# Final RMS norm tail: who squares and sums the last tiles, order of the statistics matmul and last transposes, early table load and early mean-square read

A Trainium2 kernel in raw Bass, reviewed for correctness before it was run.

## The reference

~~~python
import jax, jax.numpy as jnp
from jax import lax
import numpy as np
D_MODEL = 1024
BATCH = 1
SEQ = 256
DEPTH = 2
DEC_BATCH = 8
DEC_SEQ = 1
PAST_LEN = 2048
PAGE_SIZE = 128
D_CONV = D_MODEL // 2
CONV_W = 3
RET_HEADS = 4
RET_DK = 128
RET_DV = 128
D_RET = RET_HEADS * RET_DK
RET_CHUNK = 128
ROPE_BASE = 10000.0
D_FF = 3584
N_EXPERTS = 8
TOP_K = 2
D_EXPERT = 3584
D_PLE = 256
EPS = 1e-6
N_IN = 3 * D_CONV + 4 * D_RET + 2 * D_MODEL
N_DENSE = (DEPTH + 1) // 2
N_MOE = DEPTH // 2
kernel_name = "hybrid_conv_retention_moe_decoder_step"
def rms_norm(x, g):
    x32 = x.astype(jnp.float32)
    y = x32 * lax.rsqrt(jnp.mean(x32 * x32, axis=-1, keepdims=True) + EPS) * g.astype(jnp.float32)
    return y.astype(x.dtype)
def rope(x, pos):
    half = x.shape[-1] // 2
    inv = ROPE_BASE ** (-jnp.arange(half, dtype=jnp.float32) / half)
    ang = pos[:, None] * inv[None, :]
    cos = jnp.cos(ang)[None, :, None, :]
    sin = jnp.sin(ang)[None, :, None, :]
    x1, x2 = x[..., :half], x[..., half:]
    return jnp.concatenate([x1 * cos - x2 * sin, x2 * cos + x1 * sin], axis=-1)
def short_conv(u, buf, w):
    T = u.shape[1]
    full = jnp.concatenate([buf.astype(u.dtype), u], axis=1)
    y = w[0] * full[:, 0:T]
    for j in range(1, CONV_W):
        y = y + w[j] * full[:, j:j + T]
    return y, full[:, T:]
def retention_chunk(q, k, v, state, log_gamma):
    L = q.shape[1]
    idx = jnp.arange(L, dtype=jnp.float32)
    diff = idx[:, None] - idx[None, :]
    mask = diff >= 0
    decay = jnp.where(mask[None], jnp.exp(jnp.where(mask, diff, 0.0)[None] * log_gamma[:, None, None]), 0.0)
    scores = jnp.einsum('blhd,bmhd->bhlm', q, k) * decay[None]
    intra = jnp.einsum('bhlm,bmhe->blhe', scores, v)
    q_dec = jnp.exp((idx + 1.0)[:, None] * log_gamma[None, :])
    inter = jnp.einsum('blhd,bhde->blhe', q, state) * q_dec[None, :, :, None]
    k_dec = jnp.exp((L - 1.0 - idx)[:, None] * log_gamma[None, :])
    new_state = jnp.exp(L * log_gamma)[None, :, None, None] * state + jnp.einsum(
        'blhd,blhe->bhde', k * k_dec[None, :, :, None], v)
    return intra + inter, new_state
def retention(q, k, v, state, log_gamma):
    b, T, h, dk = q.shape
    dv = v.shape[-1]
    chunk = RET_CHUNK if T % RET_CHUNK == 0 else T
    n = T // chunk
    if n == 1:
        return retention_chunk(q, k, v, state, log_gamma)
    to_chunks = lambda a: a.reshape(b, n, chunk, h, a.shape[-1]).transpose(1, 0, 2, 3, 4)
    def step(s, inp):
        qc, kc, vc = inp
        o, s2 = retention_chunk(qc, kc, vc, s, log_gamma)
        return s2, o
    s_final, o = lax.scan(step, state, (to_chunks(q), to_chunks(k), to_chunks(v)))
    return o.transpose(1, 0, 2, 3, 4).reshape(b, T, h, dv), s_final
def swiglu(h, w_gu, w_down):
    g, u = jnp.split(h @ w_gu, 2, axis=-1)
    return (jax.nn.silu(g) * u) @ w_down
def moe(h, w_router, w_gu, w_down):
    logits = (h @ w_router).astype(jnp.float32)
    top_v, top_i = lax.top_k(logits, TOP_K)
    top_w = jax.nn.softmax(top_v, axis=-1)
    gates = jnp.sum(jax.nn.one_hot(top_i, N_EXPERTS, dtype=jnp.float32) * top_w[..., None], axis=-2)
    gates = gates.astype(h.dtype)
    out = jnp.zeros_like(h)
    for e in range(N_EXPERTS):
        out = out + gates[:, e:e + 1] * swiglu(h, w_gu[e], w_down[e])
    return out
def mixer(xn, conv_buf, ret_state, pos, w_in, conv_w, w_conv_out, w_ret_out, w_o, log_gamma):
    b, T, _ = xn.shape
    z = xn @ w_in
    cuts = [D_CONV, 2 * D_CONV, 3 * D_CONV,
            3 * D_CONV + D_RET, 3 * D_CONV + 2 * D_RET, 3 * D_CONV + 3 * D_RET, 3 * D_CONV + 4 * D_RET,
            3 * D_CONV + 4 * D_RET + D_MODEL]
    cb, cc, ch, q, k, v, g, ga, gr = jnp.split(z, cuts, axis=-1)
    conv_out, new_buf = short_conv(cc * ch, conv_buf, conv_w)
    a = (cb * conv_out) @ w_conv_out
    q = rope(q.reshape(b, T, RET_HEADS, RET_DK).astype(jnp.float32), pos)
    k = rope(k.reshape(b, T, RET_HEADS, RET_DK).astype(jnp.float32), pos) * (RET_DK ** -0.5)
    v = v.reshape(b, T, RET_HEADS, RET_DV).astype(jnp.float32)
    o, new_state = retention(q, k, v, ret_state.astype(jnp.float32), log_gamma)
    mu = jnp.mean(o, axis=-1, keepdims=True)
    var = jnp.mean(jnp.square(o - mu), axis=-1, keepdims=True)
    o = ((o - mu) * lax.rsqrt(var + EPS)).reshape(b, T, RET_HEADS * RET_DV)
    r = (jax.nn.silu(g.astype(jnp.float32)) * o).astype(xn.dtype) @ w_ret_out
    m = jax.nn.sigmoid(ga) * a + jax.nn.sigmoid(gr) * r
    return m @ w_o, new_buf, new_state
def trunk(x, p, conv_bufs, ret_states, pos0, weights):
    (norm_mix_g, w_in, conv_w, w_conv_out, w_ret_out, w_o, norm_ffn_g,
     w_dense_gu, w_dense_down, w_router, w_exp_gu, w_exp_down,
     norm_ple_g, w_ple, w_ple_gate, norm_final_g) = weights
    b, T, D = x.shape
    pos = pos0 + jnp.arange(T, dtype=jnp.float32)
    log_gamma = jnp.log(1.0 - 2.0 ** (-5.0 - jnp.arange(RET_HEADS, dtype=jnp.float32)))
    new_bufs, new_states = [], []
    for i in range(DEPTH):
        mix, nb, ns = mixer(rms_norm(x, norm_mix_g[i]), conv_bufs[i], ret_states[i], pos,
                            w_in[i], conv_w[i], w_conv_out[i], w_ret_out[i], w_o[i], log_gamma)
        new_bufs.append(nb)
        new_states.append(ns)
        x = x + mix
        hn = rms_norm(x, norm_ffn_g[i])
        if i % 2 == 0:
            f = swiglu(hn, w_dense_gu[i // 2], w_dense_down[i // 2])
        else:
            f = moe(hn.reshape(b * T, D), w_router[i // 2], w_exp_gu[i // 2],
                    w_exp_down[i // 2]).reshape(b, T, D)
        x = x + f
        gate = jax.nn.sigmoid(rms_norm(x, norm_ple_g[i]) @ w_ple_gate[i])
        x = x + gate * (p[i] @ w_ple[i])
    return rms_norm(x, norm_final_g), jnp.stack(new_bufs), jnp.stack(new_states)
def setup_inputs(seed: int = 0) -> dict:
    key = jax.random.key(seed)
    ks = jax.random.split(key, 32)
    f32 = jnp.float32
    nrm = lambda k, shape, scale: jax.random.normal(k, shape, f32) * scale
    gain = lambda k, shape: 1.0 + 0.02 * jax.random.normal(k, shape, f32)
    return {
        "x_prompt": nrm(ks[0], (BATCH, SEQ, D_MODEL), 1.0),
        "x_sample": nrm(ks[1], (DEC_BATCH, DEC_SEQ, D_MODEL), 1.0),
        "state_conv": nrm(ks[2], (DEPTH, DEC_BATCH, CONV_W - 1, D_CONV), 1.0),
        "state_ret": nrm(ks[3], (DEPTH, DEC_BATCH, RET_HEADS, RET_DK, RET_DV), 0.1),
        "p_prompt": nrm(ks[4], (DEPTH, BATCH, SEQ, D_PLE), 1.0),
        "p_sample": nrm(ks[5], (DEPTH, DEC_BATCH, DEC_SEQ, D_PLE), 1.0),
        "norm_mix_g": gain(ks[6], (DEPTH, D_MODEL)),
        "w_in": nrm(ks[7], (DEPTH, D_MODEL, N_IN), D_MODEL ** -0.5),
        "conv_w": nrm(ks[8], (DEPTH, CONV_W, D_CONV), CONV_W ** -0.5),
        "w_conv_out": nrm(ks[9], (DEPTH, D_CONV, D_MODEL), D_CONV ** -0.5),
        "w_ret_out": nrm(ks[10], (DEPTH, RET_HEADS * RET_DV, D_MODEL), (RET_HEADS * RET_DV) ** -0.5),
        "w_o": nrm(ks[11], (DEPTH, D_MODEL, D_MODEL), D_MODEL ** -0.5),
        "norm_ffn_g": gain(ks[12], (DEPTH, D_MODEL)),
        "w_dense_gu": nrm(ks[13], (N_DENSE, D_MODEL, 2 * D_FF), D_MODEL ** -0.5),
        "w_dense_down": nrm(ks[14], (N_DENSE, D_FF, D_MODEL), D_FF ** -0.5),
        "w_router": nrm(ks[15], (N_MOE, D_MODEL, N_EXPERTS), D_MODEL ** -0.5),
        "w_exp_gu": nrm(ks[16], (N_MOE, N_EXPERTS, D_MODEL, 2 * D_EXPERT), D_MODEL ** -0.5),
        "w_exp_down": nrm(ks[17], (N_MOE, N_EXPERTS, D_EXPERT, D_MODEL), D_EXPERT ** -0.5),
        "norm_ple_g": gain(ks[18], (DEPTH, D_MODEL)),
        "w_ple": nrm(ks[19], (DEPTH, D_PLE, D_MODEL), D_PLE ** -0.5),
        "w_ple_gate": nrm(ks[20], (DEPTH, D_MODEL, D_MODEL), D_MODEL ** -0.5),
        "norm_final_g": gain(ks[21], (D_MODEL,)),
    }
def reference(x_prompt, x_sample, state_conv, state_ret, p_prompt, p_sample,
              norm_mix_g, w_in, conv_w, w_conv_out, w_ret_out, w_o, norm_ffn_g,
              w_dense_gu, w_dense_down, w_router, w_exp_gu, w_exp_down,
              norm_ple_g, w_ple, w_ple_gate, norm_final_g):
    weights = (norm_mix_g, w_in, conv_w, w_conv_out, w_ret_out, w_o, norm_ffn_g,
               w_dense_gu, w_dense_down, w_router, w_exp_gu, w_exp_down,
               norm_ple_g, w_ple, w_ple_gate, norm_final_g)
    b = x_prompt.shape[0]
    zero_conv = jnp.zeros((DEPTH, b, CONV_W - 1, D_CONV), x_prompt.dtype)
    zero_ret = jnp.zeros((DEPTH, b, RET_HEADS, RET_DK, RET_DV), jnp.float32)
    y_prompt, conv_prompt, ret_prompt = trunk(x_prompt, p_prompt, zero_conv, zero_ret, 0.0, weights)
    y_sample, conv_sample, ret_sample = trunk(x_sample, p_sample, state_conv, state_ret,
                                              float(PAST_LEN), weights)
    return (y_prompt, y_sample, conv_prompt, ret_prompt, conv_sample, ret_sample)
_drawn_inputs = setup_inputs
def setup_inputs(seed=0):
    import zlib
    import numpy as np
    out = dict(_drawn_inputs(seed))
    spreads = {}
    factors = {'norm_ple_g': 5.186, 'norm_final_g': 2.73}
    for name, (base, spread) in spreads.items():
        noise = np.random.default_rng([zlib.crc32(name.encode()), seed]).standard_normal(out[name].shape)
        drawn = base * np.exp(spread * noise) if base else spread * noise
        out[name] = __import__('jax').numpy.asarray(drawn.astype(out[name].dtype))
    for name, factor in factors.items():
        out[name] = (out[name] * factor).astype(out[name].dtype)
    return out
~~~

## The kernel before

This version passed the check below.

Parts that the change does not touch are left out, as marked.

~~~python
import numpy as np
import concourse.bass as bass
from concourse import mybir
from contextlib import ExitStack
D = 1024
SEQ = 256
NB = 8
T = SEQ + NB
KT = D // 128
DC = 512
NH = 4
DK = 128
DR = NH * DK
DFF = 3584
NE = 8
DEPTH = 2
CW = 3
EPS = 1e-6
PAST = 2048
TT = 88
CH = 2048
RAW, CAST = 6, 3
AHEAD = 2
RING = 3
LINE = 128
C_ID, C_ONE, C_CENT = 0, 128, 256
C_COS, C_SIN = 384, 384 + T
C_DEC = C_SIN + T
C_KD = C_DEC + NH * SEQ
C_EYE24 = C_KD + NH * 2
C_M1, C_M2 = C_EYE24 + 8, C_EYE24 + 9
C_IOTA = C_EYE24 + 10
C_TRI = C_IOTA + 128
C_ROW = C_TRI + TT
C_SLOT = C_ROW + 3
NCONST = C_SLOT + 1
NSMALL = 80 + DEPTH * 64 + 64
GAMMA = [1.0 - 2.0 ** (-5.0 - h) for h in range(NH)]
def constants():
# ... lines 40 to 60 left out
    c[:24, C_EYE24:C_EYE24 + 8] = np.tile(np.eye(8), (3, 1))
# ... lines 62 to 80 left out
CB = chunk_bases()
MOE_CHUNKS = 42
MOE_TURNS = MOE_CHUNKS // RAW
SLOTS = 10
ITEMS = 3 * NE
# ... lines 86 to 97 left out
TB = tile_bases()
NORM_OF = {("in", 0): 0, ("ffn", 0): 1, ("ple", 0): 2, ("in", 1): 3, ("ffn", 1): 4, ("ple", 1): 5}
GAIN = {0: 0, 3: 8, 1: 16, 4: 24, 2: 32, 5: 40, 6: 48}
CONVW = 56
def program(nc, A, O):
    F32, F32R, I32, U32 = mybir.dt.float32, mybir.dt.float32r, mybir.dt.int32, mybir.dt.uint32
    ALU, ACT = mybir.AluOpType, mybir.ActivationFunctionType
    ds = bass.ds
    es = ExitStack()
    with es:
        def sb(name, shape, dt=F32):
            return es.enter_context(nc.sbuf_tensor(name, shape, dt))
        def sem(name):
            return es.enter_context(nc.semaphore(name))
# ... lines 112 to 131 left out
        FR = 28 * T
# ... lines 133 to 141 left out
        PS = es.enter_context(nc.psum_tensor("PS", [128, 8, 512], F32))
# ... lines 143 to 182 left out
        FIN_AT = (0, 128, T - 128)
        FIN_BANK = ((3, 4), (5, 6), (7, 0))
        LAST_BANK = (5, 6, 2, 3, 4, 5, 6, 2)
        PG_BANK = (0, 1, 2, 4, 5, 6, 1, 2)
        PW1 = TB[1]["pw"]
        PW_BANK = ((PW1 - 3) % RING, (PW1 - 2) % RING)
        TOKL_BANK = (5, 6, (PW1 - 1) % RING)
        TOKENS = [(t, h) for h in range(2) for t in range(3)]
# ... lines 191 to 203 left out
        NROW = 3 * TT + 128
        hrow = nc.dram_tensor("normed_rows", (3 * TT, D), F32, kind="Internal").ap()
        yrow = nc.dram_tensor("expert_rows", (NROW, D), F32, kind="Internal").ap()
# ... lines 207 to 290 left out
        SQR = {0: 0, 3: 8, 5: 16, 6: 24}
        scrt = scr[:, :].rearrange("p (t c) -> p t c", c=T)
        def sq_tile(norm, j):
            return (pgt if norm in (0, 5) else scrt)[:, j, :]
        def xg_tile(j):
# ... lines 296 to 308 left out
        IN_BANK = {TB[0]["in"] + 3: 4, TB[0]["in"] + 4: 5, TB[0]["in"] + 5: 6}
# ... lines 310 to 313 left out
        FREE_AFTER = {PG0 + 3 + i: None for i in range(4)}
# ... lines 315 to 442 left out
                sp.wait_ge(out_left, i + 1)
                sp.wait_ge(out_right, i + 1)
                sp.dma_start(O["y_prompt"][0, 128 * i:128 * i + 128, :], xtok[:, i, :]).then_inc(out_sent, 16)
            sp.wait_ge(out_sent, 48)
        @block.gpsimd
        def _(pool):
            n_chain = [0]
            def link(ins):
                n_chain[0] += 1
                ins.then_inc(pool_chain, 1)
                pool.wait_ge(pool_chain, n_chain[0])
            def squares(norm):
                tiles = KT
                for j in range(tiles):
                    pool.wait_ge(*x_at(norm, j))
                    if j == 0:
                        pool.wait_ge(stat_ready, turn_of(norm))
                        link(pool.tensor_tensor(sacc[:, :], x[:, 0, :], x[:, 0, :], ALU.mult))
                    else:
                        link(pool.tensor_tensor(sq[:, :], x[:, j, :], x[:, j, :], ALU.mult))
                        ins = pool.tensor_tensor(sacc[:, :], sacc[:, :], sq[:, :], ALU.add)
                        if j == tiles - 1:
                            ins.then_inc(sq_ready, 1)
                            pool.wait_ge(sq_ready, norm + 1)
                        else:
                            link(ins)
            def sums(norm):
                tiles = {0: 4, 6: 6}.get(norm, KT)
                for j in range(1, tiles):
                    pool.wait_ge(sqr_done, SQR[norm] + j + 1)
                    if j == 1 and norm > 0:
                        pool.wait_ge(stat_ready, turn_of(norm))
                    first = sq_tile(norm, 0) if j == 1 else sacc[:, :]
                    ins = pool.tensor_tensor(sacc[:, :], first, sq_tile(norm, j), ALU.add)
                    if j == tiles - 1:
                        ins.then_inc(sq_ready, 1)
                        pool.wait_ge(sq_ready, norm + 1)
                    else:
                        link(ins)
            pool.memset(ub[:, :, 0:2], 0.0).then_inc(pad_done, 1)
            pool.wait_ge(pad_done, 1)
            sums(0)
            pool.dma_start(praw, A["p_tiles"]).then_inc(in_p, 16)
            for l in range(DEPTH):
                t = TB[l]
                if l > 0:
                    pool.wait_ge(chunk_begun, CB[l]["in"] + 1)
                    pool.wait_ge(so_sent, 16 * l)
                def load_state(h):
                    r = 4 * l + h
                    if r >= 2:
                        pool.wait_ge(s_sent[r % 2], 16 * (r // 2))
                        pool.wait_ge(bank3_ready, 6 * l + h + 1 if h >= 2 else 6 * l - 6 + h + 5)
                    pool.dma_start(St[r % 2], A["state_tiles"][l, h]).then_inc(s_in[r % 2], 16)
                load_state(0)
# ... lines 498 to 586 left out
        def dense_act(act, cast, root, split_x):
            b, t = CB[0], TB[0]
            def pair(q, c, tile, turns=0):
                gb = ffn_tiles(q)[0]
# ... lines 591 to 599 left out
                c0 = b["ffn"] + 22 * hf
                t0 = t[f"gu{hf}"]
                if hf == 0:
                    cast(c0 + AHEAD)
                    root(1)
                    act.wait_ge(tile_taken, t0 + 2)
                    nc.scalar.activation(ffn_tiles(0)[0], ffn_tiles(0)[0], ACT.Silu).then_inc(f_silu, 1)
                    cast(c0 + 1 + AHEAD)
                else:
                    pair(7, c0, t0)
                with act.Fori(0, 2) as it:
                    for q in range(3):
                        pair(7 * hf + 1 + q, c0 + 2 + 2 * q, t0 + 4 + 4 * q, it)
                        hi(7 * hf + q, q, it)
                hi(7 * hf + 6, 6)
                for i in range(8):
                    cast(c0 + 14 + i + AHEAD)
                    if hf == 1 and i > 0:
                        split_x(2, (i - 1,))
            split_x(2, (7,))
        def ple_act(act, cast, root, split_x, square, l, turns=0):
            b, t = CB[l], TB[l]
            last = l == DEPTH - 1
            norm = NORM_OF["ple", l]
            def sigmoid(j):
                act.wait_ge(tile_taken, t["pg"] + j + 1)
                nc.scalar.activation(pg_tile(l, j), pg_tile(l, j), ACT.Sigmoid).then_inc(psig, 1)
            def final_tile(j):
                act.wait_ge(*x_at(6, j))
                nc.scalar.activation(xg_tile(j), x[:, j, :], ACT.Copy,
                                     scale=vec[:, GAIN[6] + j:GAIN[6] + j + 1]).then_inc(xg_done, 1)
                square(6, j)
            if last:
                root(norm)
                cast(b["pg"] + 1 + AHEAD, turns)
                for j in range(KT):
                    sigmoid(j)
                    if j >= 2:
                        final_tile(j - 2)
                final_tile(6)
                final_tile(7)
                return
            for i in range(4):
                if i > 0:
                    sigmoid(2 * i - 1)
                if i < 3:
                    cast(b["pg"] + i + AHEAD, turns)
                if i > 0:
                    split_x(3, (2 * i - 2, 2 * i - 1))
                if 0 < i < 3:
                    square(3, 2 * i - 2)
                    square(3, 2 * i - 1)
                if i == 2:
                    cast(b["pg"] + 3 + AHEAD, turns)
                sigmoid(2 * i)
            square(3, 4)
            square(3, 5)
            sigmoid(7)
            split_x(3, (6, 7))
            square(3, 6)
            square(3, 7)
            cast(CB[1]["in"] + AHEAD)
        def after(eng, sem_, n):
            if not (isinstance(n, int) and n <= 0):
                eng.wait_ge(sem_, n)
        def moe_act(act, cast, root, split_x, square, take_pw):
            b = CB[1]["ffn"]
            def token(n):
# ... lines 668 to 679 left out
            act.wait_ge(lg_done, 1)
            nc.scalar.activation(rt[:, 0:3], PS[0:TT, 7, 24:27], ACT.Abs_reciprocal_sqrt, bias=epsb[0:TT, :],
                                 scale=1.0 / D).then_inc(route_act, 1)
            token(4)
            token(5)
# ... lines 685 to 701 left out
            def gate(m):
                act.wait_ge(g_ready, m + 1)
                nc.scalar.activation(sgm, PS[:, 2, :], ACT.Silu, scale=srs[:, 0:1]).then_inc(sg_done, 1)
            def hi(m):
                act.wait_ge(aT_ready, m + 1)
# ... lines 707 to 711 left out
            def row_outputs(it):
                act.wait_ge(y_ready, it + 1)
                after(act, ys_sent, it * 16)
                for i in range(2):
                    nc.scalar.activation(ys[:, 512 * i:512 * i + 512], PS[:, i, :], ACT.Copy,
                                         scale=sgate[:, 0:1]).then_inc(ys_done, 1)
            def group(g, m, back=None, fetch=None, tail=False):
                for s in range(6):
# ... lines 720 to 766 left out
            for i in range(2):
                act.wait_ge(*((y_ready, last + 1) if i else (y_left, 1)))
                nc.scalar.activation(yh[:, 512 * i:512 * i + 512], PS[:, i, :], ACT.Copy,
                                     scale=sgate[:, 0:1]).then_inc(yh_done, 1)
            cast(b + 5 + AHEAD, last * 7 + 6)
            for j in range(KT):
# ... lines 773 to 783 left out
        def _(act):
            def cast(c, turns=0):
# ... lines 786 to 788 left out
                nc.scalar.activation(whi[:, c % CAST, :], raw[:, c % RAW, :], ACT.Copy).then_inc(hi_done, 1)
            def split_x(norm, tiles=range(KT)):
                for j in tiles:
                    act.wait_ge(*x_at(norm, j))
                    nc.scalar.activation((ph2t if norm == 2 else xht)[:, j, :], x[:, j, :], ACT.Copy,
                                         scale=vec[:, GAIN[norm] + j:GAIN[norm] + j + 1]).then_inc(xh_ready, 1)
            def square(norm, j):
                act.wait_ge(*x_at(norm, j))
                nc.scalar.activation(sq_tile(norm, j), x[:, j, :], ACT.Square).then_inc(sqr_done, 1)
            def root(norm):
                k = turn_of(norm)
                act.wait_ge(stat_ready, k + 1)
                if k > 0:
                    act.wait_ge(rstd_ready, k)
                nc.scalar.activation(sq_root[:, :], PS[:, 3, 0:T], ACT.Abs_reciprocal_sqrt, bias=epsb[:, :],
                                     scale=1.0 / D).then_inc(root_ready, 1)
            act.dma_start(small[:, :], A["small_tiles"]).then_inc(in_small, 16)
            act.wait_ge(eps_done, 1)
            nc.scalar.activation(sgate[:, :], epsb[:, :], ACT.Copy).then_inc(xh_ready, 1)
            act.nop().then_inc(xh_ready, 1)
            act.wait_ge(in_small, 16)
# ... lines 810 to 821 left out
            for l in range(DEPTH):
# ... lines 823 to 847 left out
                for s in range(SLOTS):
                    if s < NH:
                        h = s
                        act.wait_ge(bank3_ready, 6 * l + s + 1)
                        for i in range(2):
                            nc.scalar.activation(ktok[:, 128 * i:128 * i + 128], PS[:, 3, 128 * i:128 * i + 128], ACT.Copy,
                                                 scale=kd[:, 2 * h + i:2 * h + i + 1]).then_inc(ktok_ready, 1)
                        if s == 0:
                            act.wait_ge(kv_zero, l + 1)
                        nc.scalar.activation(kst, PS[0:24, 3, 256:384], ACT.Copy, scale=m1).then_inc(ktok_ready, 1)
                        nc.scalar.activation(kraw, PS[0:24, 3, 256:384], ACT.Copy).then_inc(kraw_ready, 1)
                    if 2 <= s < NH + 2:
# ... lines 860 to 868 left out
                    if s == 7:
                        act.wait_ge(var_ready, l + 1)
                        nc.scalar.activation(gstat[:, 1, :], PS[0:TT, 3, 0:12], ACT.Abs_reciprocal_sqrt, bias=epsb[0:TT, :],
                                             scale=1.0 / DK).then_inc(groot_ready, 1)
                    cast(slot_chunk(b, s) + AHEAD)
                    if s == 0:
# ... lines 875 to 919 left out
                else:
                    moe_act(act, cast, root, split_x, square, take_pw)
            act.wait_ge(stat_ready, 6)
            nc.scalar.activation(frs[:, 0, :], PS[:, 1, 0:3], ACT.Abs_reciprocal_sqrt, bias=epsb[:, :],
                                 scale=1.0 / D).then_inc(root_ready, 1)
            act.wait_ge(frs_ready, 1)
            for i in range(3):
                act.wait_ge(finT_ready, 1)
                nc.scalar.activation(xtok[:, i, 0:512], PS[:, FIN_BANK[i][0], :], ACT.Copy,
                                     scale=frs[:, 1, i:i + 1]).then_inc(out_left, 1)
            act.wait_ge(out_left, 3)
            act.wait_ge(out_right, 3)
            act.dma_start(O["y_sample"][:, 0, :], xtok[128 - NB:128, 2, :]).then_inc(out_sent, 16)
        def dense_dve(dve, v, cast, recip, take, split_x):
            b, t = CB[0], TB[0]
            def pair(q, c, p, turns=0, first=False, pos=None):
                gb, ub_, ab = ffn_tiles(q)
# ... lines 937 to 969 left out
                    if hf == 1 and i > 0:
                        split_x(16, 2, i - 1)
                    p = t[f"down{hf}"] + i
                    dve.wait_ge(tile_ready, p + 1)
                    v.tensor_tensor(x[:, i, :], PS[:, p % RING, 0:T], x[:, i, :], ALU.add).then_inc(tile_taken, 1)
                    dve.wait_ge(tile_taken, p + 1)
            split_x(16, 2, 7)
        def ple_dve(dve, v, cast, recip, take, split_x, l, turns=0):
            b, t = CB[l], TB[l]
            last = l == DEPTH - 1
            def add(j):
                n = 8 * l + j
                dve.wait_ge(psig, n + 1)
                v.tensor_tensor(pg_tile(l, j), zt[:, 20 + j, :], pg_tile(l, j), ALU.mult).then_inc(pprod, 1)
                dve.wait_ge(pprod, n + 1)
                v.tensor_tensor(x[:, j, :], x[:, j, :], pg_tile(l, j), ALU.add).then_inc(x_ready, 1)
                dve.wait_ge(x_ready, n + 1)
            def mine(j):
                take(t["pg"] + j, pg_tile(l, j), rstd[:, :])
            if last:
                cast(b["pg"] + AHEAD, turns)
                recip(NORM_OF["ple", l])
                mine(0)
                mine(1)
                cast(b["pg"] + 1 + AHEAD, turns)
                for j in range(2, KT):
                    add(j - 2)
                    mine(j)
                add(6)
                add(7)
                dve.wait_ge(sq_ready, 7)
                dve.wait_ge(sqr_done, SQR[6] + 7)
                v.tensor_tensor(nwt[:, :], sacc[:, :], sq_tile(6, 6), ALU.add).then_inc(sum_done, 1)
                return
            for i in range(4):
                if i > 0:
                    mine(2 * i - 1)
                    add(2 * i - 2)
                    add(2 * i - 1)
                if i < 3:
                    cast(b["pg"] + i + AHEAD, turns)
                if i > 0:
                    split_x(24, 3, 2 * i - 2)
                mine(2 * i)
                if i > 0:
                    split_x(24, 3, 2 * i - 1)
                if i == 3:
                    cast(b["pg"] + i + AHEAD, turns)
            mine(7)
            add(6)
            add(7)
            split_x(24, 3, 6)
            split_x(24, 3, 7)
        def moe_dve(dve, v, cast, recip, take, split_x, link, n_chain, newton):
            b = CB[1]["ffn"]
            def token_rest(n):
                tile, h = TOKENS[n]
                dve.wait_ge(tokl_ready, n + 1)
                v.tensor_copy(htok_l[:, tile, 512 * h:512 * h + 512],
                              PS[0:TT, TOKL_BANK[n % 3], :]).then_inc(tokl_done, 1)
# ... lines 1030 to 1054 left out
            dve.wait_ge(dve_chain, n_chain[0])
            link(v.tensor_copy(idf[:, :, :], idx[:, :, :]))
            for i in range(2):
                ins = v.tensor_tensor(eq[:, i], iota8.unsqueeze(1).to_broadcast([TT, 3, 8]),
# ... lines 1059 to 1115 left out
            def outputs():
                for i in range(2):
                    dve.wait_ge(yh_done, i + 1)
                    v.scalar_tensor_tensor(yl[:, 512 * i:512 * i + 512], PS[:, i, :], sgate[:, 0:1],
                                           yh[:, 512 * i:512 * i + 512].bitcast(F32),
                                           ALU.mult, ALU.subtract).then_inc(yl_done, 1)
            def row_sums(tiles):
                for j in tiles:
                    dve.wait_ge(accT_ready, j + 1)
# ... lines 1125 to 1230 left out
            outputs()
            dve.wait_ge(acc_added, KT)
            for j in range(KT):
                dve.wait_ge(scat_ready, j + 1)
# ... lines 1235 to 1241 left out
        def _(dve):
            v = nc.vector
            n_chain = [0]
            def link(ins):
                n_chain[0] += 1
                ins.then_inc(dve_chain, 1)
# ... lines 1248 to 1267 left out
            def recip(norm):
                k = turn_of(norm)
                dve.wait_ge(root_ready, k + 1)
                v.tensor_scalar(nwt[:, :], PS[:, 3, 0:T], 1.0 / D, EPS, ALU.mult, ALU.add).then_inc(ms_ready, 1)
                dve.wait_ge(ms_ready, k + 1)
                newton(rstd[:, :], nwt[:, :], sq_root[:, :], rstd_ready)
# ... lines 1274 to 1277 left out
            v.memset(sq[:, :], 0.0).then_inc(warm_ready, 1)
            v.memset(epsb[:, :], EPS).then_inc(eps_done, 1)
            dve.nop().then_inc(tile_taken, 1)
            dve.wait_ge(in_small, 16)
# ... lines 1282 to 1301 left out
            for j in range(4, 7):
                dve.wait_ge(sqr_done, SQR[0] + j + 2)
                if j > 4:
                    dve.wait_ge(sum_done, j - 4)
                v.tensor_tensor(nwt[:, :], sq_tile(0, 4) if j == 4 else nwt[:, :], sq_tile(0, j + 1),
                                ALU.add).then_inc(sum_done, 1)
            for l in range(DEPTH):
                b, t = CB[l], TB[l]
# ... lines 1310 to 1371 left out
                for s in range(SLOTS):
                    if 1 <= s < NH + 1:
                        r = 4 * l + s - 1
                        def state(hf):
                            dve.wait_ge(kv_outer, 2 * r + hf + 1)
                            S = St[r % 2][:, 512 * hf:512 * hf + 512]
# ... lines 1378 to 1400 left out
                    if s == 7:
                        dve.wait_ge(groot_ready, l + 1)
                        link(v.tensor_scalar(gstat[:, 0, :], PS[0:TT, 3, 0:12], 1.0 / DK, EPS, ALU.mult, ALU.add))
                        newton(gstat[:, 1, :], gstat[:, 0, :], gstat[:, 1, :])
                        v.tensor_tensor(diag, ident[0:TT, 0:TT].unsqueeze(1).to_broadcast([TT, 12, TT]),
# ... lines 1406 to 1440 left out
                            m_rest(j - 2)
                cast(b["ret"] + 1 + AHEAD)
                m_rest(6)
                m_rest(7)
                fn = NORM_OF["ffn", l]
                for i in range(4):
                    cast(b["o"] + i + AHEAD)
                    if l == 1 and i == 0:
                        dve.wait_ge(wr_hi, 1)
                        v.tensor_tensor(wrl[:, :], wrr[:, :], wrh[:, :].bitcast(F32), ALU.subtract).then_inc(wr_lo, 1)
                    for j in (2 * i, 2 * i + 1):
                        p = t["o"] + j
                        dve.wait_ge(tile_ready, p + 1)
                        v.tensor_tensor(x[:, j, :], PS[:, in_bank(p), 0:T], x[:, j, :], ALU.add).then_inc(tile_taken, 1)
                        dve.wait_ge(tile_taken, p + 1)
                        if i > 0 and j == 2 * i:
                            split_x(8 * (1 + 3 * l), fn, j - 1)
                    split_x(8 * (1 + 3 * l), fn, 2 * i)
                split_x(8 * (1 + 3 * l), fn, 7)
                if l == 0:
                    dense_dve(dve, v, cast, recip, take, split_x)
                    recip(NORM_OF["ple", 0])
                    cast(b["pw"] + AHEAD)
                    dve.wait_ge(tile_taken, t["pg"])
                    ple_dve(dve, v, cast, recip, take, split_x, 0)
                else:
                    moe_dve(dve, v, cast, recip, take, split_x, link, n_chain, newton)
            dve.wait_ge(root_ready, 6)
            link(v.tensor_scalar(frs[:, 2, :], PS[:, 1, 0:3], 1.0 / D, EPS, ALU.mult, ALU.add))
            newton(frs[:, 1, :], frs[:, 2, :], frs[:, 0, :], frs_ready)
            dve.wait_ge(frs_ready, 1)
            for i in range(3):
                dve.wait_ge(finT_ready, 1)
                v.tensor_scalar(xtok[:, i, 512:1024], PS[:, FIN_BANK[i][1], :], frs[:, 1, i:i + 1], None,
                                ALU.mult).then_inc(out_right, 1)
        def x_split(n8):
            return xl_ready, [n8 + k + 1 for k in range(KT)]
        def pw_pe(chunk, l):
            b, t = CB[l], TB[l]
            chunk(b["pw"], t["pw"], 2, 8, ph[:, 2 * l:2 * l + 2, :], pl[:, 2 * l:2 * l + 2, :], norm=2, at_tile=4)
        def ple_pe(pe, chunk, stat, l, turns=0):
            b, t = CB[l], TB[l]
            for i in range(4):
                ah, al = (ph2t, pl2t) if l == 0 else (xht, xlt)
                chunk(b["pg"] + i, t["pg"] + 2 * i, 8, 2, ah, al, turns=turns,
                      each=(x_split({0: 16, 1: 40}[l]) if i == 0 else None))
        def moe_pe(pe, ready, three, tiles_hi, tile_lo, stat):
            mm = nc.tensor.matmul
            b = CB[1]["ffn"]
            PWC = CB[1]["pw"]
            def pw_tile(j):
                if j == 0:
                    ready(PWC)
                pe.wait_ge(tile_taken, PW1 - 2 + j if j < 2 else PW1 + j - 1)
                for k in range(2):
                    at = 1024 * k + 128 * j
# ... lines 1497 to 1500 left out
            def token(src, bank, n):
                tile, h = TOKENS[n]
                for k in range(4):
                    ins = mm(PS[0:TT, bank, 128 * k:128 * k + 128],
                             src[:, 4 * h + k, TT * tile:TT * tile + TT], idr[:, :], start=True, stop=True)
                return ins
            def token_hi(n):
# ... lines 1508 to 1526 left out
            pe.wait_ge(wr_lo, 1)
            for k in range(KT):
                pe.wait_ge(xl_ready, 32 + k + 1)
                ins = three(PS[0:NE, 7, 0:T], wrh[:, 8 * k:8 * k + 8], wrl[:, 8 * k:8 * k + 8],
                            xht[:, k, :], xlt[:, k, :], k == 0, k == KT - 1)
            ins.then_inc(lgT_ready, 1)
            token_hi(3)
# ... lines 1534 to 1613 left out
            def turn(m):
# ... lines 1615 to 1617 left out
                ins.then_inc(aT_ready, 1)
            def row_sums(tiles):
                pe.wait_ge(acc_in, 48)
                for j in tiles:
# ... lines 1622 to 1626 left out
                    ins.then_inc(accT_ready, 1)
            def scatter(tiles):
                for j in tiles:
                    out = PS[:, LAST_BANK[j], 0:T]
                    if j >= 5:
                        pe.wait_ge(moe_done, j - 4)
                    mm(out, yh[:, 128 * j:128 * j + 128], selT, start=True, stop=False)
                    mm(out, yl[:, 128 * j:128 * j + 128], selT, start=False, stop=True).then_inc(scat_ready, 1)
            def table(it):
                for i in range(3):
# ... lines 1637 to 1708 left out
            up(b + 2, 1, 3, 0, u_rdy)
            pe.wait_ge(tile_taken, TB[1]["pg"])
            item(0, None, 1)
            boundary(0)
# ... lines 1713 to 1716 left out
            for s in range(2):
                pe.wait_ge(aTl_done, last * 7 + 7 + s)
                down_chunk(b + 4, last * 7 + 6, s, False, True, halves=s == 1)
            pe.wait_ge(acc_added, KT)
            pe.wait_ge(selT_done, 1)
            pe.wait_ge(yl_done, 1)
# ... lines 1723 to 1759 left out
        def _(pe):
# ... lines 1761 to 1776 left out
            def chunk(c, p, nk, nt, ah, al, turns=0, turns12=0, each=None, norm=None, at_tile=0, at_k=None):
                ready(c, turns)
                W = nt * 128
# ... lines 1780 to 1808 left out
            def two_late(c, p, each, norm):
# ... lines 1810 to 1827 left out
                some(1, (6, 7)).then_inc(tile_ready, 1)
                some(2, (6, 7), True).then_inc(tile_ready, 1)
                some(3, (6, 7)).then_inc(tile_ready, 1)
            def tiles_hi(c, p, ks, ns, begins=True):
                for k in ks:
                    for n in ns:
# ... lines 1834 to 1847 left out
            def first_in():
# ... lines 1849 to 1881 left out
                pe.wait_ge(sq_ready, 1)
                pe.wait_ge(sum_done, 3)
                pe.wait_ge(in_id, 16)
                mm(PS[:, 3, 0:T], ones, sacc[:, :], start=True, stop=False)
                mm(PS[:, 3, 0:T], ones, nwt[:, :], start=False, stop=True).then_inc(stat_ready, 1)
            def in_chunk(i):
                p = TB[0]["in"] + 2 * i
                ready(i)
                for n in range(2):
                    if i in (3, 4) and 2 * i + n < 9:
                        pe.wait_ge(tile_taken, TB[0]["in"] + 2 * i + n - 5)
                    elif i > 2:
                        pe.wait_ge(tile_taken, p + n - RING + 1)
# ... lines 1895 to 1900 left out
            def stat(norm):
                pe.wait_ge(sq_ready, norm + 1)
                if norm > 0:
                    pe.wait_ge(ms_ready, turn_of(norm))
                mm(PS[:, 3, 0:T], ones, sacc[:, :], start=True, stop=True).then_inc(stat_ready, 1)
            pe.wait_ge(warm_ready, 1)
            for i in range(6):
                ins = mm(PS[:, 7, 0:T], sq[:, 0:128], sq[:, :], start=True, stop=True)
            ins.then_inc(tile_ready, 1)
            for l in range(DEPTH):
# ... lines 1911 to 1925 left out
                for s in range(SLOTS):
                    if s > 0 and s <= NH:
# ... lines 1928 to 1934 left out
                        def outer(hf):
                            mm(PS[:, 7, :].rearrange("p (b e) -> p b e", b=4), kst128, vd128[:, 4 * hf:4 * hf + 4, :],
                               start=True, stop=True).then_inc(kv_outer, 1)
                        outer(0)
                        for i in range(2):
# ... lines 1940 to 1943 left out
                        mm(PS[:, 5, 128:256], vtok[:, 128:256], sc[:, 256:384], start=False, stop=True,
                           skip_group_check=True).then_inc(o_ready, 1)
                        pe.wait_ge(s_new, 2 * r + 1)
                        outer(1)
# ... lines 1948 to 1961 left out
                    if s < NH:
                        for i in range(2):
                            nc.tensor.transpose(PS[:, 6, 128 * i:128 * i + 128], Vt[:, s, 128 * i:128 * i + 128], ident)
                        nc.tensor.transpose(PS[0:24, 6, 256:384], sq[:, 96 + 24 * s:120 + 24 * s], ident).then_inc(vT_ready, 1)
                        mm(PS[:, 4, 0:256], Kt[:, s, 0:128], Qt[:, s, 0:256], start=True, stop=True)
                        mm(PS[:, 4, 256:384], Kt[:, s, 128:256], Qt[:, s, 128:256], start=True, stop=True).then_inc(score_ready, 1)
                    if s == 6:
                        pe.wait_ge(os_taken, 4 * l + 4)
                        pe.wait_ge(o_taken, 4 * l + 4)
                        for h in range(NH):
                            ins = mm(PS[:, 4 + h, 0:T], centre, Qt[:, h, :], start=True, stop=True)
                        ins.then_inc(cent_ready, 1)
                    if s == 7:
                        pe.wait_ge(osq_ready, l + 1)
                        for h in range(NH):
                            for i in range(3):
                                ins = mm(PS[0:TT, 3, 3 * h + i:3 * h + i + 1], rtmp[:, h, TT * i:TT * i + TT],
                                         ones[:, 0:1], start=True, stop=True)
                        ins.then_inc(var_ready, 1)
                    if s == 8:
                        pe.wait_ge(diag_ready, l + 1)
                        for h in range(NH):
                            ins = mm(PS[:, 4 + h, 0:T], ones[0:TT, :], diag[:, 3 * h:3 * h + 3, :], start=True, stop=True)
                        ins.then_inc(rsb_ready, 1)
                    if s < 2:
# ... lines 1987 to 1999 left out
                        c0, t0 = b["ffn"] + 22 * hf, t[f"gu{hf}"]
                        if hf == 0:
                            chunk(c0, t0, 8, 2, xht, xlt, each=x_split(8), norm=1, at_tile=1, at_k=2)
                        else:
                            chunk(c0, t0, 8, 2, xht, xlt)
                        chunk(c0 + 1, t0 + 2, 8, 2, xht, xlt)
                        with pe.Fori(0, 2) as it:
                            for s in range(6):
                                chunk(c0 + 2 + s, t0 + 4 + 2 * s, 8, 2, xht, xlt, turns=it, turns12=12 * it)
                        for i in range(8):
                            chunk(c0 + 14 + i, t[f"down{hf}"] + i, 14, 1, frt[:, 0:14, :], frt[:, 14:28, :],
                                  each=(f_lo, [7 * hf + k // 2 + 1 for k in range(14)]) if i == 0 else None)
                    pw_pe(chunk, l)
                    ple_pe(pe, chunk, stat, 0)
                else:
                    moe_pe(pe, ready, three, tiles_hi, tile_lo, stat)
            pe.wait_ge(ms_ready, 5)
            def final(k):
                if k in (0, 4):
                    pe.wait_ge(tile_taken, TB[1]["pg"] + (6 if k else 5))
                pe.wait_ge(xg_done, k + 1)
                for i, at in enumerate(FIN_AT):
                    ins = nc.tensor.transpose(PS[:, FIN_BANK[i][k // 4], 128 * (k % 4):128 * (k % 4) + 128],
                                              xg_tile(k)[:, at:at + 128], ident)
                return ins
            for k in range(7):
                final(k)
            final(7).then_inc(finT_ready, 1)
            pe.wait_ge(sum_done, 4)
            pe.wait_ge(sqr_done, SQR[6] + 8)
            pe.wait_ge(tile_taken, TB[1]["pg"] + 7)
            for i, at in enumerate(FIN_AT):
                for n, part in enumerate((nwt, sq_tile(6, 7))):
                    ins = mm(PS[:, 1, i:i + 1], part[:, at:at + 128], ones[:, 0:1], start=n == 0, stop=n == 1)
            ins.then_inc(stat_ready, 1)
_WEIGHTS = ["w_in", "w_conv_out", "w_ret_out", "w_o", "w_dense_gu", "w_dense_down", "w_exp_gu", "w_exp_down",
            "w_ple", "w_ple_gate"]
_OUTS = [("y_prompt", (1, SEQ, D)), ("y_sample", (NB, 1, D)), ("conv_tiles", (DEPTH, 128, 4, 18)),
         ("ret_tiles", (DEPTH, 128, NH, DK)), ("state_tiles", (DEPTH, NH, 128, NB * DK))]
def tiles_of(rows):
    return np.ascontiguousarray(np.swapaxes(rows, -1, -2).reshape(*rows.shape[:-2], -1, 128, rows.shape[-2]))
def laid_out(inputs):
    given = {name: np.ascontiguousarray(inputs[name]) for name in _WEIGHTS}
    xs = np.concatenate([inputs["x_prompt"][0], inputs["x_sample"][:, 0]])
    given["x_tiles"] = np.ascontiguousarray(tiles_of(xs).transpose(1, 0, 2))
    ps = np.concatenate([inputs["p_prompt"][:, 0], inputs["p_sample"][:, :, 0]], axis=1)
    given["p_tiles"] = np.ascontiguousarray(tiles_of(ps).reshape(4, 128, T).transpose(1, 0, 2))
    gains = [inputs["norm_mix_g"], inputs["norm_ffn_g"], inputs["norm_ple_g"], inputs["norm_final_g"], inputs["conv_w"]]
    vecs = np.concatenate([np.asarray(g).reshape(-1, 128) for g in gains])
    convs = tiles_of(np.asarray(inputs["state_conv"]).reshape(DEPTH, 2 * NB, DC)).transpose(2, 0, 1, 3).reshape(128, -1)
    router = np.asarray(inputs["w_router"])[0].reshape(KT, 128, NE).transpose(1, 0, 2).reshape(128, -1)
    given["small_tiles"] = np.ascontiguousarray(np.concatenate([vecs.T, convs, router], axis=1))
    state = np.asarray(inputs["state_ret"]).transpose(0, 2, 3, 1, 4)
    given["state_tiles"] = np.ascontiguousarray(state.reshape(DEPTH, NH, DK, NB * DK))
    given["constants"] = constants()
    return given
def kernel(**inputs):
    import concourse.bacc as bacc
    from concourse.bass_utils import run_bass_kernel_spmd
    nc = bacc.Bacc("TRN2", target_bir_lowering=False, num_devices=1)
    arrays, A, O = {}, {}, {}
    for name, a in laid_out(inputs).items():
        arrays[f"in_{name}"] = a
        A[name] = nc.dram_tensor(f"in_{name}", a.shape, mybir.dt.from_np(a.dtype), kind="ExternalInput").ap()
    for name, shape in _OUTS:
        O[name] = nc.dram_tensor(f"out_{name}", shape, mybir.dt.float32, kind="ExternalOutput").ap()
# ... lines 2066 to 2076 left out
~~~

## The change

The change shortens the serial tail of the final norm. Pool now folds seven squared tiles, and DVE squares tile 7 itself and adds the Pool sum, so PE needs one statistics matmul per token block and can issue it before the last transposes. ACT runs a small Abs_reciprocal_sqrt early so the table switch is hidden. DVE computes the scaled mean square as soon as the statistics are in PSUM, leaving only the Newton step after the ACT root.

~~~diff
--- before.py
+++ after.py
@@ -466,9 +466,9 @@
                             pool.wait_ge(sq_ready, norm + 1)
                         else:
                             link(ins)
             def sums(norm):
-                tiles = {0: 4, 6: 6}.get(norm, KT)
+                tiles = {0: 4, 6: 7}.get(norm, KT)
                 for j in range(1, tiles):
                     pool.wait_ge(sqr_done, SQR[norm] + j + 1)
                     if j == 1 and norm > 0:
                         pool.wait_ge(stat_ready, turn_of(norm))
@@ -623,22 +623,28 @@
             norm = NORM_OF["ple", l]
             def sigmoid(j):
                 act.wait_ge(tile_taken, t["pg"] + j + 1)
                 nc.scalar.activation(pg_tile(l, j), pg_tile(l, j), ACT.Sigmoid).then_inc(psig, 1)
-            def final_tile(j):
+            def final_gain(j):
                 act.wait_ge(*x_at(6, j))
                 nc.scalar.activation(xg_tile(j), x[:, j, :], ACT.Copy,
                                      scale=vec[:, GAIN[6] + j:GAIN[6] + j + 1]).then_inc(xg_done, 1)
-                square(6, j)
             if last:
                 root(norm)
                 cast(b["pg"] + 1 + AHEAD, turns)
-                for j in range(KT):
+                for j in range(KT - 1):
                     sigmoid(j)
                     if j >= 2:
-                        final_tile(j - 2)
-                final_tile(6)
-                final_tile(7)
+                        final_gain(j - 2)
+                        square(6, j - 2)
+                final_gain(5)
+                square(6, 5)
+                square(6, 6)
+                sigmoid(7)
+                final_gain(6)
+                nc.scalar.activation(sq_root[:, 0:1], epsb[:, :], ACT.Abs_reciprocal_sqrt, bias=epsb[:, :],
+                                     scale=1.0 / D)
+                final_gain(7)
                 return
             for i in range(4):
                 if i > 0:
                     sigmoid(2 * i - 1)
@@ -993,14 +999,16 @@
                 mine(1)
                 cast(b["pg"] + 1 + AHEAD, turns)
                 for j in range(2, KT):
                     add(j - 2)
+                    if j == 7:
+                        add(6)
                     mine(j)
-                add(6)
                 add(7)
+                v.tensor_tensor(sq_tile(6, 7), x[:, 7, :], x[:, 7, :], ALU.mult).then_inc(sum_done, 1)
+                dve.wait_ge(sum_done, 4)
                 dve.wait_ge(sq_ready, 7)
-                dve.wait_ge(sqr_done, SQR[6] + 7)
-                v.tensor_tensor(nwt[:, :], sacc[:, :], sq_tile(6, 6), ALU.add).then_inc(sum_done, 1)
+                v.tensor_tensor(nwt[:, :], sacc[:, :], sq_tile(6, 7), ALU.add).then_inc(sum_done, 1)
                 return
             for i in range(4):
                 if i > 0:
                     mine(2 * i - 1)
@@ -1464,10 +1472,11 @@
                     dve.wait_ge(tile_taken, t["pg"])
                     ple_dve(dve, v, cast, recip, take, split_x, 0)
                 else:
                     moe_dve(dve, v, cast, recip, take, split_x, link, n_chain, newton)
+            dve.wait_ge(stat_ready, 6)
+            link(v.tensor_scalar(frs[:, 2, :], PS[:, 1, 0:3], 1.0 / D, EPS, ALU.mult, ALU.add))
             dve.wait_ge(root_ready, 6)
-            link(v.tensor_scalar(frs[:, 2, :], PS[:, 1, 0:3], 1.0 / D, EPS, ALU.mult, ALU.add))
             newton(frs[:, 1, :], frs[:, 2, :], frs[:, 0, :], frs_ready)
             dve.wait_ge(frs_ready, 1)
             for i in range(3):
                 dve.wait_ge(finT_ready, 1)
@@ -2023,16 +2032,14 @@
                                               xg_tile(k)[:, at:at + 128], ident)
                 return ins
             for k in range(7):
                 final(k)
+            pe.wait_ge(tile_taken, TB[1]["pg"] + 7)
+            pe.wait_ge(sum_done, 5)
+            for i, at in enumerate(FIN_AT):
+                ins = mm(PS[:, 1, i:i + 1], nwt[:, at:at + 128], ones[:, 0:1], start=True, stop=True)
+            ins.then_inc(stat_ready, 1)
             final(7).then_inc(finT_ready, 1)
-            pe.wait_ge(sum_done, 4)
-            pe.wait_ge(sqr_done, SQR[6] + 8)
-            pe.wait_ge(tile_taken, TB[1]["pg"] + 7)
-            for i, at in enumerate(FIN_AT):
-                for n, part in enumerate((nwt, sq_tile(6, 7))):
-                    ins = mm(PS[:, 1, i:i + 1], part[:, at:at + 128], ones[:, 0:1], start=n == 0, stop=n == 1)
-            ins.then_inc(stat_ready, 1)
 _WEIGHTS = ["w_in", "w_conv_out", "w_ret_out", "w_o", "w_dense_gu", "w_dense_down", "w_exp_gu", "w_exp_down",
             "w_ple", "w_ple_gate"]
 _OUTS = [("y_prompt", (1, SEQ, D)), ("y_sample", (NB, 1, D)), ("conv_tiles", (DEPTH, 128, 4, 18)),
          ("ret_tiles", (DEPTH, 128, NH, DK)), ("state_tiles", (DEPTH, NH, 128, NB * DK))]
~~~

## The check

The check is the build for the chip, then a run in the instruction-level simulator with its race detector on. The run must end, and the outputs must be finite and agree with the reference within bounds. The ways it can end:

A. it passes
B. a data race: two accesses to the same memory (SBUF, PSUM or DRAM) that nothing orders, a PSUM bank conflict among them
C. a semaphore race: a wait that different increments can meet, or an increment or clear that is not ordered with a wait and can change what the wait sees
D. deadlock or hang: instructions wait on each other for ever, whether the build finds the cycle, the simulator stops, or the run times out
E. NaN or inf turns up in an output or on the way
F. wrong values: finite, but they differ from the reference by more than the check allows
G. a read of memory that was never written or still holds another tile's data, or an access out of bounds
H. the build refuses the kernel: no space, an operand or instruction that the hardware rules do not allow, or a check of the builder such as low-precision accumulation
I. the chip stops the program with an error

## The review, before the run

**ACT/DVE order in the last PLE block.** ACT runs `sigmoid(0..6)` with gains and squares 0..4, then gain and square 5, square 6, `sigmoid(7)`, gain 6, the dummy root and gain 7.
- `square(6, 6)` needs `add(6)`, which DVE now runs before `mine(7)`. `add(6)` needs `sigmoid(6)`, which needs `mine(6)` from the previous DVE trip.
- `sigmoid(7)` needs `mine(7)`, whose PE tile is issued before any `final(k)`. There is no cycle.

**Counts.**
- `sqr_done` for norm 6 now ends at 24 + 7 = 31. Pool's `sums(6)` runs j = 1..6 and waits for at most 31. The old wait for 32 is gone.
- `sq_ready` reaches 7 once, on j = 6.
- `sum_done` has three increments from norm 0, then 4 (square of tile 7) and 5 (final add). DVE waits for 4 between them and PE waits for 5. All increments come from DVE.
- `xg_done` still rises in tile order 0..7. `stat_ready` and `root_ready` still end at 6.

**Buffers.**
- `sq_tile(6, 7)` changes writer from ACT to DVE. DVE writes it after `add(7)`, which waited for `psig` from `sigmoid(7)`, so it inherits ACT's earlier ordering.
- `x[:, 7, :]` is read after `dve.wait_ge(x_ready, n + 1)`.
- `sacc` is read after `sq_ready` 7. `nwt` is read by PE after `sum_done` 5.
- The dummy activation writes `sq_root[:, 0:1]`. The last visible reader is the Newton step of `recip(5)`, earlier on DVE than the `add(6)` that ACT waited for in `final_gain(6)`. Its operands are all [128, 1], and `epsb` was written at the start.

**PE and PSUM writes.** Bank 1 held gate tile 6 (`PG_BANK[6]` = 1), and `tile_taken >= pg + 7` shows that tile was taken. The three matmuls write columns 0..2 with start and stop set, so no partial sum is lost. `final(7)` then writes banks 4, 6 and 0, away from bank 1. `stat_ready` sits on the last of the three matmuls, and PE finishes matmuls in order.

**Numerics.** The sum is the same eight squares in another order. The dummy root of a positive number is finite.

**Bank 1 after the statistics: the place that deserves the least trust.** ACT does `act.wait_ge(stat_ready, 6)` and reads `PS[:, 1, 0:3]` into `frs[:, 0, :]`. Before the change DVE did `dve.wait_ge(root_ready, 6)` before reading the same three columns, so ACT's read had finished.

Now DVE does `dve.wait_ge(stat_ready, 6)` and reads `PS[:, 1, 0:3]` at once. The wait on `root_ready` comes after this read. One increment releases both engines onto the same bank and all four quadrants, and nothing orders the two reads.

Two reads cannot corrupt each other in an ordinary memory. In the Trainium skill, "PSUM — Partial Sum Buffer" says that any two different engines in one bank and quadrant collide, ScalarE read against VectorE read included, with an error and mostly wrong data.

The visible code respects this elsewhere. `recip` waits for `root_ready` before reading `PS[:, 3, 0:T]`. The group norm waits for `groot_ready` before reading `PS[0:TT, 3, 0:12]`. `outputs()` waits for `yh_done`. The output copies split banks between the engines. This edit removes that order at one place.

The remaining doubt is whether the detector counts read against read as a bank conflict. If it looks only for pairs with a write, the rest of the change appears sound. The repair is to restore the wait on `root_ready` ahead of the PSUM read, or to give each engine its own copy of the sums in a separate bank.

Chances: A 37, B 54, C 2, D 2, E 1, F 1, G 1, H 1, I 1.

Forecast: B

## The result

The version failed with a data race.

~~~text
PsumBankConflict: PSUM bank conflict (core 0): Activation READ(PS) and the earlier DVE READ(PS) both use PSUM bank 1, partitions 0-31, and nothing orders them: the earlier instruction is DVE instruction #1247 and engine Activation is only synchronized with DVE instructions through #1246. Two engines may not access one 2048-byte PSUM bank within the same 32-partition quadrant at the same time, reads included and whether or not their bytes overlap (here partitions 0-127 on DVE and 0-127 on Activation): the bank is one single-ported RAM per partition and the hardware does not arbitrate. On trn2 the NEFF runs to completion and NRT reports TRAINIUM_NC_ERROR_TYPE_PSUM_COLLISION (NRT_EXEC_COMPLETED_WITH_ERR, code 1004), a colliding read can return corrupted data and a colliding Activation or DVE write is mostly dropped; measured for every pairing of a PE write, an Activation read or write and a DVE read or write in one block, clean across quadrants and across banks. Order the two with a semaphore wait, or put them on different banks. (neuron-cc's scheduler fences such pairs, in a pass concourse does not run; Tile serializes the accesses to each PSUM bank.)
Prior Instruction I-5277 : DVE TensorScalarPtr wait:S[stat_ready]>=6 out=[dt.float32@frs_set+6:[[9, 128], [1, 3]]] in=[dt.float32@PS_set+512:[[4096, 128], [1, 3]], 0.0009765625, 0.000001] op0=AluOpType.mult reverse0=False op1=AluOpType.add reverse1=False apply_transpose=False is_tensor_scalar_addr=False is_scalar_tensor_tensor=False is_tensor_tensor_scan=False negate_second_output=False  update:S[dve_chain]++1
Current Instruction I-2955 : ACT Activation wait:S[stat_ready]>=6 out=[dt.float32@frs_set:[[9, 128], [1, 3]]] in=[dt.float32@PS_set+512:[[4096, 128], [1, 3]], dt.float32@epsb_set:[[1, 128], [1, 1]], 0.0009765625, 0] func=ActivationFunctionType.Abs_reciprocal_sqrt  update:S[root_ready]++1
~~~

## The repair

A later version passed the same check. Against the failing version:

~~~diff
--- before.py
+++ after.py
@@ -1467,21 +1467,20 @@
                 split_x(8 * (1 + 3 * l), fn, 7)
                 if l == 0:
                     dense_dve(dve, v, cast, recip, take, split_x)
                     recip(NORM_OF["ple", 0])
                     cast(b["pw"] + AHEAD)
                     dve.wait_ge(tile_taken, t["pg"])
                     ple_dve(dve, v, cast, recip, take, split_x, 0)
                 else:
                     moe_dve(dve, v, cast, recip, take, split_x, link, n_chain, newton)
-            dve.wait_ge(stat_ready, 6)
+            dve.wait_ge(root_ready, 6)
             link(v.tensor_scalar(frs[:, 2, :], PS[:, 1, 0:3], 1.0 / D, EPS, ALU.mult, ALU.add))
-            dve.wait_ge(root_ready, 6)
             newton(frs[:, 1, :], frs[:, 2, :], frs[:, 0, :], frs_ready)
             dve.wait_ge(frs_ready, 1)
             for i in range(3):
                 dve.wait_ge(finT_ready, 1)
                 v.tensor_scalar(xtok[:, i, 512:1024], PS[:, FIN_BANK[i][1], :], frs[:, 1, i:i + 1], None,
                                 ALU.mult).then_inc(out_right, 1)
         def x_split(n8):
             return xl_ready, [n8 + k + 1 for k in range(KT)]
         def pw_pe(chunk, l):
~~~

## Why

The fault lies in the final-norm tail, where two engines read the statistics that PE leaves in columns 0 to 2 of bank 1. ACT has `act.wait_ge(stat_ready, 6)` and then an `Abs_reciprocal_sqrt` from `PS[:, 1, 0:3]` into `frs[:, 0, :]`, which increments `root_ready`. The change gave DVE `dve.wait_ge(stat_ready, 6)`, followed at once by a `tensor_scalar` from the same `PS[:, 1, 0:3]` into `frs[:, 2, :]`. DVE's `dve.wait_ge(root_ready, 6)` now comes after that read.

The order of events is short. PE waits for `sum_done` to reach 5, issues three matmuls into bank 1, and the last one raises `stat_ready` to 6. That one increment releases both readers. It orders PE's write before each read, but says nothing about one read against the other.

The tool's message shows this on both sides. DVE's `TensorScalarPtr` carries `wait:S[stat_ready]>=6` and the `Activation` carries the same wait. Both inputs are `PS_set+512`, the first column of bank 1 with 512 columns to a bank, over 128 partitions. ACT is "only synchronized with DVE instructions through #1246", while the read is #1247. ACT's knowledge of DVE therefore stops one instruction short. This fits a chain from DVE's last `sum_done` increment through PE to `stat_ready`, though lines left out do not let instruction #1246 be named for certain.

The two outputs are different columns of `frs`, so SBUF is not at issue. The matching input bytes are not the reason either. The checker's rule covers any two engines in one bank and quadrant, reads included, whether or not the bytes overlap.

Before the change the wait on `root_ready` stood in front of DVE's read. ACT raises `root_ready` on completion of its own read, so that wait did two jobs. It protected the value of `frs[:, 0, :]` for `newton`, and it kept the two engines out of bank 1 at the same time. The change kept the first job and lost the second.

The repair changes only these waits. `dve.wait_ge(root_ready, 6)` moves back in front of the `tensor_scalar` and is the line that cures the fault: DVE starts only after ACT's read has completed. Removing `dve.wait_ge(stat_ready, 6)` is tidying, since ACT waited for it before raising `root_ready`. The later `root_ready` wait goes because the same wait now stands earlier. This is a real ordering and does not merely quiet the checker. Its price is the overlap of the mean-square step with ACT's root.

Every other part of the change stands in the passing version: Pool's seven tiles, DVE's square of tile 7, the early table load, the single matmul per token block and the later `final(7)`. That run clears them as far as this check goes.

Two other repairs follow from the rule: a second copy of the sums in another free bank, or ACT waiting for DVE's read. Both are not run. How much time either would save over the repair shown is not settled.

## On a chip

Yes, if the two reads overlap in time, which can happen because one increment releases both; each read covers only three columns, and how often they would meet is not measured. The Trainium skill's page "PSUM — Partial Sum Buffer" and the tool message both say that ScalarE and VectorE reads of one bank and quadrant collide on trn2: the run ends with status 1004 and a read may return wrong data. A wrong value in `frs` would feed the scale of the final outputs; no chip run of this kernel is shown.

## The review in hindsight

The review named the cause and chose the right letter. The step that decided it was comparing DVE's wait before and after the edit: "One increment releases both engines onto the same bank and all four quadrants, and nothing orders the two reads." It then set that against `recip`, the group norm and `outputs()`, which all wait for ACT before DVE reads the shared bank. The break from that pattern was visible in the diff read beside ACT's unchanged tail, which the diff does not show.

It left 37 points on a pass because it did not know whether the detector counts two reads as a conflict. The message settles that: "reads included". The first repair it proposed, restoring the `root_ready` wait ahead of the PSUM read, is the one that passed. Its other option, separate banks, is not run.

The places it found safe, such as the `sum_done` counts and the dummy root, were kept unchanged in the passing version.

## What to carry to other kernels

When a wait is moved later to overlap two engines, list everything the old position ordered, not only the value the wait is named after. In PSUM, two engines reading one bank in one quadrant need an order between them just as a write and a read do. If both readers wait on the same semaphore value from the producer, those waits order them after the producer and not against each other. Chain one behind the other, or give them separate banks.
